# A change to a kernel

A Trainium2 kernel in raw Bass. Each change is traced through the code before it is run; then its result is given, and at the end why.

## The inputs

From the reference program:

~~~python
D_MODEL = 1024
BATCH = 1
SEQ = 256
DEPTH = 2
CTX_LEN = 256
GRID_W = 64
NORM_EPS = 1e-6
HY_WIDTH = 1024
HY_SHORT = 3
HY_EMB = 33
HY_BANDS = (HY_EMB - 1) // 2
HY_HIDDEN = 64
HY_TARGET = 1e-2
HY_SHORT_DECAY_PCT = 0.3
HY_LONG_DECAY_PCT = 1.5
ATT_HEADS = 8
ATT_KV_HEADS = 2
HEAD_DIM = 128
ATT_WIDTH = ATT_HEADS * HEAD_DIM
Q_BLOCK = 128
ROPE_THETA = 10000.0
EVEN_MIX = HY_WIDTH + ATT_WIDTH
EVEN_SPLITS = (3 * HY_WIDTH, HY_WIDTH, ATT_WIDTH, ATT_KV_HEADS * HEAD_DIM, ATT_KV_HEADS * HEAD_DIM, ATT_WIDTH)
EVEN_IN = sum(EVEN_SPLITS)
ML_HEADS = 8
ML_QK = 128
ML_V = 256
ML_WIDTH = ML_HEADS * ML_V
ML_CHUNK = 64
ML_SHORT = 3
ODD_SPLITS = (ML_HEADS * ML_QK, ML_HEADS * ML_QK, ML_WIDTH, ML_WIDTH, ML_WIDTH, 4 * ML_HEADS)
ODD_IN = sum(ODD_SPLITS)
N_EVEN = (DEPTH + 1) // 2
N_ODD = DEPTH // 2
MLA_HEADS = 8
MLA_Q_RANK = 256
MLA_KV_RANK = 128
MLA_NOPE = 64
MLA_ROPE = 32
MLA_V = 64
MOBA_HEADS = 8
MOBA_HEAD_DIM = 64
MOBA_BLOCK = 256
MOBA_TOPK = 3
RET_HEADS = 4
def setup_inputs(seed=0):
    out = dict(first_inputs(seed))
    for name, value in second_inputs(seed + 1).items():
        if name != "x":
            out[name + "_2"] = value
    return out
def setup_inputs(seed=0):
    import zlib
    import numpy as np
    out = dict(_drawn_inputs(seed))
    spreads = {}
    factors = {'g_post': 2.942,
     'e_conv_b': 4.243,
     'e_filt_freq': 6.403,
     'e_q_norm': 8.0,
     'e_k_norm': 8.0,
     'o_conv_b': 8.0,
     'o_head_norm': 3.843,
     'attn_norm_2': 3.288,
     'mla_q_norm_2': 8.0,
     'mla_kv_norm_2': 6.817,
     'ret_gn_w_2': 8.0,
     'ret_gn_b_2': 8.0,
     'final_norm_2': 7.47,
     'mlp_norm_2': 8.0}
    for name, (base, spread) in spreads.items():
        noise = np.random.default_rng([zlib.crc32(name.encode()), seed]).standard_normal(out[name].shape)
        drawn = base * np.exp(spread * noise) if base else spread * noise
        out[name] = jnp.asarray(drawn.astype(out[name].dtype))
    for name, factor in factors.items():
        out[name] = (out[name] * factor).astype(out[name].dtype)
    return out
~~~

## The kernel

This version passes the check below. Parts that the changes do not touch are left out, as marked.

~~~python
from contextlib import ExitStack, contextmanager
import math
import numpy as np
import concourse.bass as bass
from concourse import mybir
ALU = mybir.AluOpType
ACT = mybir.ActivationFunctionType
AX = mybir.AxisListType
F32 = mybir.dt.float32
F32R = mybir.dt.float32r
P = 128
D = 1024
KC = D // P
SEQ = 256
NT = 2 * SEQ // P
# ... lines 16 to 29 left out
BANK = 512
# ... lines 31 to 48 left out
class Chain:
    def __init__(self, sem):
        self.sem, self.n = sem, 0
# ... lines 52 to 55 left out
class Core:
    def __init__(self, nc, a, ctx):
# ... lines 58 to 62 left out
        self.cols = sb("cols", [P, NCOL])
        self.ident = sb("ident", [P, P])
# ... lines 65 to 69 left out
        self.ps = ctx.enter_context(nc.psum_tensor("psum", [P, 8, BANK], F32))
        keep = lambda name: ctx.enter_context(nc.semaphore(name))
# ... lines 72 to 78 left out
    def lasting(self, name):
        return self.ctx.enter_context(self.nc.semaphore(name))
# ... lines 81 to 88 left out
    def phase(self):
        old, self.old = self.old, self.fresh
        self.fresh = ([], ExitStack())
        with self.nc.Block() as block:
            if old[0]:
                @block.gpsimd
                def _(pool):
# ... lines 96 to 100 left out
        at = COL_AT[name] + i
        return self.cols[:, at:at + n]
class Split:
    def __init__(self, nc, c, name, shape):
        self.nc = nc
        self.lead = c.enter_context(nc.sbuf_tensor(name + "_lead", shape, F32R))
        self.rest = c.enter_context(nc.sbuf_tensor(name + "_rest", shape, F32R))
# ... lines 108 to 113 left out
class Joined(Split):
    def __init__(self, nc, c, name, shape):
        self.nc = nc
        self.pair = c.enter_context(nc.sbuf_tensor(name + "_pair", [shape[0], 2] + shape[1:], F32R))
        self.lead, self.rest = self.pair[:, 0], self.pair[:, 1]
# ... lines 119 to 127 left out
def weight_stream(a):
    halves, units, first = [], [], {}
# ... lines 130 to 137 left out
    def cols(name, w, starts, width=BANK, chunks=None):
# ... lines 139 to 148 left out
    def rows(name, w):
# ... lines 150 to 157 left out
    chunks = [(0, 4), (0, 5), (1, 0), (1, 1), (1, 2), (1, 3)]
# ... lines 159 to 174 left out
    for h, at in ((early, 0), (early, 1), (len(halves), 0), (len(halves), 1)):
# ... lines 176 to 205 left out
class Stream:
    RAW, BUF = 4, 4
    def __init__(self, core, keep):
        self.core = core
        self.halves, self.units, self.first = weight_stream(core.a)
# ... lines 211 to 217 left out
        for u, (h, _, _, _, _) in enumerate(self.units):
# ... lines 219 to 221 left out
        self.steps, self.before, self.signalled, self.held = {}, [0], 0, {}
# ... lines 223 to 242 left out
    def raw(self, u):
        h, at, k, n, _ = self.units[u]
        return self.slot(h)[:, at:at + k * n]
    def at(self, u):
        _, _, k, n, _ = self.units[u]
# ... lines 248 to 260 left out
    def parts(self, pe, u):
        pe.wait_ge(self.rest_ready, self.split_no[u] + 1)
        _, _, k, _, _ = self.units[u]
# ... lines 264 to 268 left out
        at = next(steps, None)
# ... lines 270 to 274 left out
        at = next(now[2], None)
# ... lines 276 to 279 left out
def run_stages(core, stages):
    nc = core.nc
    with core.phase() as block:
        @block.tensor
        def _(pe):
            merge(pe, [p for s in stages for p in s.tensor])
        @block.vector
        def _(dve):
            merge(dve, [p for s in stages for p in s.vector])
        @block.scalar
        def _(act):
            merge(act, [p for s in stages for p in s.scalar])
        @block.gpsimd
        def _(pool):
            merge(pool, [p for s in stages for p in s.gpsimd])
        @block.sync
        def _(sp):
            merge(sp, [p for s in stages for p in s.sync])
class Feed(Stage):
    def __init__(self, core, denses, raws=(), prime=None, offsets=(0.02, 0.3, 0.5), late=None, floor=None, rests_later=(), leads_later=()):
        self.core, self.raws, self.prime, self.offsets, self.rests_later, self.leads_later = core, raws, prime, offsets, dict(rests_later), dict(leads_later)
        late = late or (len(core.stream.units), 0)
        self.uses = sorted((u, at + (late[1] if u >= late[0] else 0)) for d in denses for it in d.items for u, at in zip(it.units, it.at))
        for u0, least in floor or ():
            self.uses = [(u, max(at, least) if u >= u0 else at) for u, at in self.uses]
        self.vector, self.scalar, self.sync = (self.rests,), (self.leads,), (self.loads,)
# ... lines 306 to 310 left out
        for u, at in self.uses:
            yield w.split_no[u] + w.BUF - 1, at
    def leads(self, act):
        for i, at in self.ahead():
# ... lines 315 to 317 left out
        for i, at in self.ahead():
# ... lines 319 to 321 left out
        w, free = self.core.stream, []
        for i, at in self.ahead():
# ... lines 324 to 330 left out
        for h, at, sem, value in sorted(free, key=lambda z: z[0]):
# ... lines 332 to 335 left out
class Item:
    def __init__(self, units, at, groups, src, act=None, dve=None, k0=0, ready=None, ready_k=None, first=0, joined=False, hold=2, sooner=0.0):
        self.units, self.at, self.groups, self.src, self.act, self.dve, self.k0, self.ready = units, at, groups, src, act, dve, k0, ready
        self.ready_k, self.first, self.joined, self.hold, self.sooner = ready_k, first, joined, hold, sooner
# ... lines 340 to 347 left out
class Dense(Stage):
    def __init__(self, core, tag, items, banks, free=None, outs_ready=None, prior=None):
        self.core, self.items, self.banks, self.free, self.outs_ready, self.prior = core, items, banks, free, outs_ready, prior
# ... lines 351 to 353 left out
        for it in items:
# ... lines 355 to 360 left out
            for g in range(G):
                self.last_step.append((it.units[-1], g - G + 1 - (it.hold - 1) * (g < it.first)))
                by_act, by_dve = bool(it.act and it.act(g)), bool(it.dve and it.dve(g))
# ... lines 364 to 434 left out
        for n, it, g, src, at in self.outs():
# ... lines 436 to 441 left out
    def dve_outs(self, dve):
        for n, it, g, src, at in self.outs():
            if self.way[n][1]:
                yield at + (0.25 if self.way[n][0] else 0)
                if self.dves[n] == 1 and self.outs_ready:
                    self.outs_ready(dve)
                dve.wait_ge(self.core.stream.chunk, self.product_at(n))
                if self.way[n][0]:
# ... lines 450 to 457 stand in the diff
        self.x_ready, self.squares = s("x_ready") if added else None, s("squares")
        self.meaned, self.rooted = (None, None) if squared else (s("meaned"), s("rooted"))
        self.rec_ready, self.turned, self.lead_out, self.ready = s("rec_ready"), s("turned"), s("lead_out"), s("h_ready")
        self.tensor, self.vector, self.scalar = (self.turn,), (self.adds, self.stats, self.rests), (self.roots, self.leads)
    def wait_ready(self, pe, q):
# ... lines 463 to 465 left out
    def place(self, k):
        if self.second is None:
            return self.t0 + 0.5 + 0.1 * k
        return self.t0 - 0.55 + 0.01 * k if k < 4 else self.second + 0.01 * k
    def adds(self, dve):
        if self.added:
            for n in range(2 * LT):
                yield self.t0 if self.second is None else self.t0 + (-1.0, -0.9, -0.3, -0.02)[n]
                add_bank(self.core, dve, self.added, n, self.x_ready)
    def stats(self, dve):
        core, nc, st = self.core, self.core.nc, self.scratch
        yield self.t0 + 2.0
        if self.added:
            dve.wait_ge(self.x_ready, 4)
        elif self.x_in:
            self.x_in(dve)
        core.dve_chain(dve, nc.vector.tensor_tensor_reduce(st["sq"][:, 1, :], core.x[:, 1, :], core.x[:, 1, :], 1.0 / D, EPS,
                                                           ALU.mult, ALU.add, st["mean"][:, 1:2]))
        dve.wait_ge(self.squares, 1)
        last = nc.vector.tensor_scalar(st["mean"][:, 0:1], st["ssq"], 1.0 / D, EPS, ALU.mult, ALU.add)
        if self.squared:
# ... lines 487 to 493 left out
    def roots(self, act):
        nc, st = self.core.nc, self.scratch
        yield self.t0 + 1.9
        if self.added:
            act.wait_ge(self.x_ready, 4)
        elif self.x_in:
            self.x_in(act)
        nc.scalar.activation(st["sq"][:, 0, :], self.core.x[:, 0, :], ACT.Square, accum_out=st["ssq"]).then_inc(self.squares, 1)
        if self.squared:
            return
        yield self.t0 + 2.9
        act.wait_ge(self.meaned, 1)
        nc.scalar.activation(st["root"], st["mean"], ACT.Sqrt).then_inc(self.rooted, 1)
    def turn(self, pe):
# ... lines 508 to 513 stand in the diff
                self.x_in(pe, k)
            if self.free:
                self.free(pe, k)
            for t in range(LT):
                at = k % 2 * SEQ + t * P
                mm = nc.tensor.transpose(ps[:, self.banks[k // 2], at:at + P], x[:, t, k * P:(k + 1) * P], self.core.ident[:])
# ... lines 520 to 522 left out
    def leads(self, act):
        nc = self.core.nc
        for k in range(KC):
            yield self.place(k) + 0.1
            act.wait_ge(self.turned, k - k % 2 + 2)
            nc.scalar.activation(self.into.lead[:, k, 0:SEQ], self.half(k), ACT.Identity,
                                 scale=self.gain(k)).then_inc(self.lead_out, 1)
    def rests(self, dve):
        nc = self.core.nc
        for k in range(KC):
            yield self.place(k) + (0.15 if self.second is None or k < 2 else 0.6 if k < 4 else 0.2)
            dve.wait_ge(self.lead_out, k - k % 2 + 2)
            nc.vector.scalar_tensor_tensor(out=self.into.rest[:, k, 0:SEQ], in0=self.half(k),
                                           scalar=self.gain(k), in1=self.into.lead[:, k, 0:SEQ].bitcast(F32),
                                           op0=ALU.mult, op1=ALU.subtract).then_inc(self.ready, 1)
def add_bank(core, dve, added, n, x_ready):
    nc, (banks, product_at, times) = core.nc, added
# ... lines 540 to 542 left out
    if times is None:
        nc.vector.tensor_tensor(xs, xs, core.ps[:, banks[n], :], ALU.add).then_inc(x_ready, 1)
    else:
        nc.vector.scalar_tensor_tensor(out=xs, in0=core.ps[:, banks[n], :], scalar=times[:, t:t + 1], in1=xs,
                                       op0=ALU.mult, op1=ALU.add).then_inc(x_ready, 1)
class Turn(Stage):
    def __init__(self, core, tag, blocks, times, banks, act=None, dve=None, ready=None, free=None, lags=(0.3, 0.6)):
        self.core, self.blocks, self.times, self.banks, self.act, self.dve, self.lags = core, blocks, times, banks, act, dve, lags
        self.ready, self.free = ready, free
        by_act, by_dve = [bool(act and act(n)) for n in range(len(blocks))], [bool(dve and dve(n)) for n in range(len(blocks))]
        self.turned = core.sem(tag + "turned")
        self.act_out = core.sem(tag + "act_out") if any(by_act) else None
        self.dve_out = core.sem(tag + "dve_out") if any(by_dve) else None
        self.way = list(zip(by_act, by_dve))
        self.acts = [sum(by_act[:n + 1]) for n in range(len(blocks))]
        self.dves = [sum(by_dve[:n + 1]) for n in range(len(blocks))]
        self.tensor, self.vector, self.scalar = (self.turns,), (self.dve_outs,), (self.act_outs,)
# ... lines 560 to 569 left out
    def bank(self, n, w):
# ... lines 571 to 573 left out
        nc, ps = self.core.nc, self.core.ps
# ... lines 575 to 586 left out
    def act_outs(self, act):
        for n, ins in enumerate(self.blocks):
            if self.way[n][0]:
                yield self.times[n] + self.lags[0]
                act.wait_ge(self.turned, n + 1)
                self.act(n)(act, self.bank(n, len(ins) * ins[0].shape[0])).then_inc(self.act_out, 1)
    def dve_outs(self, dve):
        for n, ins in enumerate(self.blocks):
            if self.way[n][1]:
# ... lines 596 to 599 left out
                self.dve(n)(dve, self.bank(n, len(ins) * ins[0].shape[0])).then_inc(self.dve_out, 1)
def row_bcast(a, name):
    at, n = ROW_AT[name]
    return a["rows"][at:at + n].partition_broadcast(P)
class FirstRoom:
    def __init__(self, core):
# ... lines 606 to 621 left out
class Filter(Stage):
    STEP = math.pi / (2 * SEQ)
    def __init__(self, core, room, banks, layers_at, taps_at, times, sums_at, last_at):
        self.core, self.room, self.banks, self.layers_at, self.taps_at, self.times, self.sums_at, self.last_at = core, room, banks, layers_at, taps_at, times, sums_at, last_at
# ... lines 626 to 646 left out
    def fetch(self, eng):
# ... lines 648 to 651 left out
        for i in range(2):
            rows = dft[i * SEQ:(i + 1) * SEQ, :].rearrange("(p e) n -> p (e n)", e=2).rearrange("p (q n) -> p q n", q=4)
            eng.dma_start(self.room.tabs[:, 2 * i:2 * i + 2].rearrange("p e h n -> p (e h) n"), rows[:, :, 0:P]).then_inc(self.dft_in, 16)
# ... lines 655 to 657 left out
        nc, ps = self.core.nc, self.core.ps
# ... lines 659 to 672 left out
    def bank(self, way, n):
# ... lines 674 to 685 left out
        core, nc, hd, link = self.core, self.core.nc, self.hd, self.core.dve_chain
# ... lines 687 to 756 left out
    def spectra(self, pe):
        for n, j, f in self.pieces():
# ... lines 759 to 765 left out
            for i in range(2):
                mm = self.core.nc.tensor.matmul(self.bank(1, n), self.room.tabs[:, 2 * i + e, h, :], self.filt[:, 2 * i + e, j * BANK:(j + 1) * BANK], start=(i == 0), stop=(i == 1))
# ... lines 768 to 779 left out
    def outs(self, dve):
        for n, j, f in self.pieces():
            yield self.times[n] + 1.2
            dve.wait_ge(self.F_done, n + 1)
            self.core.nc.vector.tensor_copy(self.room.F[:, f, j * BANK:(j + 1) * BANK], self.bank(1, n)).then_inc(self.F_out, 1)
# ... lines 785 to 788 left out
    def ends(self, dve):
        nc, F, link = self.core.nc, self.room.F, self.core.dve_chain
        for i, (dst, even, odd, op) in enumerate(((4, 0, 1, ALU.subtract), (0, 0, 1, ALU.add), (1, 2, 3, ALU.subtract), (2, 2, 3, ALU.add))):
            yield self.last_at + 0.4 * i
            if i == 0:
                dve.wait_ge(self.F_out, 8)
# ... lines 795 to 802 stand in the diff
        self.turn_at = turn_at or [at[2 * i + 1] + lags[1] for i in range(len(chunks))]
        self.copy_at = copy_at or [at[2 * i + 1] + lags[0] for i in range(len(chunks))]
        self.take_at = take_at or [z + lags[2] - lags[1] for z in self.turn_at]
        for u in units:
            core.stream.uses(u, 1)
        s = lambda n: core.sem(tag + n)
        self.rows_out, self.spread, self.summed = s("rows_out"), s("spread"), s("summed")
        self.mod_ready = s("mod_ready") if any(j < 4 for _, j in chunks) else None
        self.columns = core.small[:, 216:248]
        self.gate_i = max([i for i, z in enumerate(chunks) if z[1] == 5], default=len(chunks))
        self.gate_layer = chunks[self.gate_i][0] if self.gate_i < len(chunks) else None
        self.tensor, self.vector, self.scalar = (self.sums, self.turns), (self.dve_copies, self.takes), (self.copies,)
    def sums(self, pe):
        nc, ps, w, cond = self.core.nc, self.core.ps, self.core.stream, self.room.cond
        B = len(self.banks)
        for n, u in enumerate(self.units):
            i, r = n // 2, n % 2
            yield self.at[n]
            if n == 0:
# ... lines 822 to 827 stand in the diff
                mm = nc.tensor.matmul(ps[32 * c:32 * c + 32, self.banks[i % B], :], cond[:, 4 * r + c, :], z[:, c, :], start=(r == 0), stop=(r == 1))
            w.mark(mm, w.done_at(u))
    def copies(self, act):
        w = self.core.stream
        for i in range(len(self.chunks)):
            if i not in self.by_dve:
                yield self.copy_at[i]
                act.wait_ge(w.chunk, w.done_at(self.units[2 * i + 1]))
                if i >= len(self.rows):
                    act.wait_ge(self.spread, i - len(self.rows) + 1)
                self.core.nc.scalar.activation(self.rows[i % len(self.rows)], self.core.ps[:, self.banks[i % len(self.banks)], :], ACT.Copy).then_inc(self.rows_out, 1)
    def dve_copies(self, dve):
        w = self.core.stream
        for i in self.by_dve:
            yield self.copy_at[i]
            dve.wait_ge(w.chunk, w.done_at(self.units[2 * i + 1]))
            if i >= len(self.rows):
                dve.wait_ge(self.spread, i - len(self.rows) + 1)
            self.core.nc.vector.tensor_copy(self.rows[i % len(self.rows)], self.core.ps[:, self.banks[i % len(self.banks)], :]).then_inc(self.rows_out, 1)
# ... lines 847 to 850 left out
    def rows_at(self):
        return self.turn_at[self.gate_i] + 0.7
    def turns(self, pe):
        nc, ps, bank = self.core.nc, self.core.ps, self.spread_bank[0]
        for i, (l, j) in enumerate(self.chunks):
# ... lines 856 to 864 left out
            if i == self.gate_i:
# ... lines 866 to 868 left out
                nc.tensor.transpose(ps[0:KC * n, bank, 0:P], self.core.gate[:, 32 + KC * g:32 + KC * (g + n)], self.core.ident[:]).then_inc(self.spread, 1)
    def takes(self, dve):
        core, nc, ps, link = self.core, self.core.nc, self.core.ps, self.core.dve_chain
        for i, (l, j) in enumerate(self.chunks):
# ... lines 873 to 877 left out
            if i == self.gate_i:
# ... lines 879 to 881 left out
                nc.vector.tensor_copy(self.gate_out, ps[0:KC * (2 - l), self.spread_bank[0], 0:P]).then_inc(self.summed, 1)
# ... lines 883 to 892 left out
    def gate_columns(self, dve, l):
        core, nc = self.core, self.core.nc
        dve.wait_ge(self.summed, self.gate_i + 1)
        sums = core.gate[:, 56:72].rearrange("p (k s) -> p k s", s=2)
        bias, gain = core.gate[:, KC * l:KC * l + KC], core.gate[:, KC * (2 + l):KC * (3 + l)]
# ... lines 898 to 902 left out
class GateConstants(Stage):
    def __init__(self, core, rows, bank, at, loaded, free):
        self.core, self.rows, self.bank, self.at, self.loaded, self.free = core, rows, bank, at, loaded, free
        self.turned = core.sem("gc_turned")
        self.tensor, self.vector = (self.turns,), (self.outs,)
    def turns(self, pe):
# ... lines 909 to 911 left out
        self.core.nc.tensor.transpose(self.core.ps[:, self.bank, 0:4 * KC], self.rows, self.core.ident[0:4 * KC, 0:4 * KC]).then_inc(self.turned, 1)
# ... lines 913 to 916 left out
class Enter(Stage):
    def __init__(self, core, room, filt, mods):
        self.core, self.room, self.filt, self.mods = core, room, filt, mods
        self.turn_at = [-11.1, -10.8, -9.2, -8.9, -2.8, -2.5, -0.9, -0.6]
        self.idle = [(-24.5, 7), (-23.2, 10)]
        s = lambda n: core.sem("in_" + n)
        self.consts, self.x_in, self.cond_ready = s("consts"), (s("x"), s("ctx")), s("cond")
        self.squares, self.meaned, self.rooted, self.scaled = s("squares"), s("meaned"), s("rooted"), s("scaled")
        self.turned, self.h_out, self.ready = s("turned"), s("h_out"), s("h_ready")
        st = core.small
        self.ssq, self.mean, self.root, self.rec = (st[:, 4 * i:4 * i + 4] for i in range(4))
# ... lines 928 to 931 left out
    def load(self, sp):
        core, a = self.core, self.core.a
# ... lines 934 to 938 left out
        for i, (name, at) in enumerate((("x", 0), ("ctx", LT))):
            sp.dma_start(core.x[:, at:at + LT, :], a[name][0].rearrange("(t p) d -> p t d", p=P)).then_inc(self.x_in[i], 16)
    def begin(self, act):
        core, a = self.core, self.core.a
        yield -60
        act.dma_start(core.cols[:], a["cols"]).then_inc(self.consts, 16)
        act.dma_start(core.ident[:], a["ident"]).then_inc(self.consts, 16)
        act.wait_ge(self.consts, 32)
    def busy(self, pe):
        for at, n in self.idle:
# ... lines 949 to 957 left out
    def conds(self, act):
# ... lines 959 to 964 left out
    def stats(self, act):
        core, nc = self.core, self.core.nc
        for t in range(NT):
            yield -16.0 + 0.05 * t
            act.wait_ge(self.x_in[t // LT], 16)
# ... lines 970 to 974 left out
    def norms(self, dve):
        core, nc = self.core, self.core.nc
        yield -14.95
        dve.wait_ge(self.squares, 1)
        nc.vector.tensor_scalar(self.mean, self.ssq, 1.0 / D, EPS, ALU.mult, ALU.add).then_inc(self.meaned, 1)
# ... lines 980 to 984 left out
    def turns(self, pe):
        nc, ps, x = self.core.nc, self.core.ps, self.core.x
        for k in range(KC):
# ... lines 988 to 990 left out
            if k >= 2:
                pe.wait_ge(self.h_out, 2 * k - 2)
# ... lines 993 to 995 left out
    def leads(self, act):
        nc, ps, mod = self.core.nc, self.core.ps, self.core.mod
        for k in range(KC):
# ... lines 999 to 1004 left out
            for s in range(2):
                nc.scalar.activation(self.h32[:, k % 2, s * SEQ:(s + 1) * SEQ], ps[:, 6 + k % 2, s * SEQ:(s + 1) * SEQ], ACT.Identity,
                                     scale=mod[:, 0, 1, k, s:s + 1], bias=mod[:, 0, 0, k, s:s + 1]).then_inc(self.h_out, 1)
    def rests(self, dve):
        core, h = self.core, self.room.h
        for k in range(KC):
            yield self.turn_at[k] + 0.3
            dve.wait_ge(self.h_out, 2 * k + 2)
# ... lines 1013 to 1016 left out
class Rotary(Stage):
    def __init__(self, core, room, dense, kv_done, q_done, at):
        self.core, self.room, self.dense, self.kv_done, self.q_done, self.at = core, room, dense, kv_done, q_done, at
        s = lambda n: core.sem("ro_" + n)
        self.tabs_in, self.folded, self.squared, self.summed = core.lasting("rope_in"), s("folded"), s("squared"), s("summed")
        self.meaned, self.rooted, self.ready, self.scales = s("meaned"), s("rooted"), s("ready"), s("scales")
        st = core.small
        self.ssq, self.root, self.rec = (st[:, 16 + 40 * i:56 + 40 * i] for i in range(3))
        self.qs, self.nqs = st[:, 136:168], st[:, 168:200]
        self.gcol = st[:, 200:202]
        self.base, self.gains = room.F[:, 4, 0:512].rearrange("p (t n) -> p t n", t=LT), room.F[:, 4, 512:768]
        self.fold = [room.qs[:, 2048 + 512 * i:2560 + 512 * i].rearrange("p (t n) -> p t n", t=LT) for i in range(2)]
        self.vector, self.scalar, self.gpsimd = (self.folds, self.sums, self.spins), (self.squares, self.roots), (self.fetch,)
        self.done = 0
# ... lines 1031 to 1090 left out
        core, nc, r, link = self.core, self.core.nc, self.room, self.core.dve_chain
# ... lines 1092 to 1120 left out
class Attention(Stage):
    def __init__(self, core, tag, room, rotary, banks, start, step, out_of):
        self.core, self.room, self.rotary, self.banks, self.start, self.step, self.out_of = core, room, rotary, banks, start, step, out_of
        self.jobs = [(n, t) for n in range(HEADS) for t in range(NT)]
        s = lambda n: core.sem(tag + n)
        self.scored, self.negmax, self.exped, self.prob_ready = s("scored"), s("negmax"), s("exped"), s("prob_ready")
        self.turned, self.probT_ready, self.valued, self.out_done = s("turned"), s("probT_ready"), s("valued"), s("out_done")
        self.prob = room.xs[:, 0:1536].rearrange("p (i n) -> p i n", i=3)
        self.probT = room.xs[:, 1536:2560].rearrange("p (i n) -> p i n", i=2)
        st = core.small
        self.top, self.ntop, self.tot = (st[:, 16 + 32 * i:48 + 32 * i] for i in range(3))
        self.tensor = (self.scores, self.turns, self.values)
        self.vector, self.scalar = (self.maxima, self.norms, self.outs), (self.exps, self.copies)
# ... lines 1134 to 1143 left out
        for j, at in self.times(0):
# ... lines 1145 to 1152 left out
        nc, ps = self.core.nc, self.core.ps
        for j, at in self.times(0.4):
# ... lines 1155 to 1160 left out
        nc, ps = self.core.nc, self.core.ps
        for j, at in self.times(0.8):
# ... lines 1163 to 1171 left out
        for j, at in self.times(1.3):
# ... lines 1173 to 1178 left out
        nc, ps = self.core.nc, self.core.ps
        for j, at in self.times(1.8):
# ... lines 1181 to 1188 left out
        nc, ps = self.core.nc, self.core.ps
        for j, at in self.times(2.1):
# ... lines 1191 to 1197 left out
        nc, ps = self.core.nc, self.core.ps
        for j, at in self.times(2.7):
# ... lines 1200 to 1210 left out
        for j, at in self.times(3.1):
# ... lines 1212 to 1218 left out
    S = dst.shape[1] // SEQ
    d, u = (z.rearrange("p (s t) -> p s t", s=S) for z in (dst, src))
    core.dve_chain(dve, nc.vector.scalar_tensor_tensor(out=d[:, :, 1:], in0=u[:, :, :SEQ - 1], scalar=w0,
                                                       in1=d[:, :, 1:], op0=ALU.mult, op1=ALU.add))
    return nc.vector.scalar_tensor_tensor(out=d[:, :, :SEQ - 1], in0=u[:, :, 1:], scalar=w2,
                                          in1=d[:, :, :SEQ - 1], op0=ALU.mult, op1=ALU.add)
class LongConv(Stage):
    def __init__(self, core, room, att, dense, gT, x0T, X, gtok, Y, T2, snorm, banks, start, step):
        self.core, self.room, self.att, self.dense, self.gT, self.x0T, self.X = core, room, att, dense, gT, x0T, X
        self.gtok, self.Y, self.T2, self.snorm, self.banks, self.start, self.step = gtok, Y, T2, snorm, banks, start, step
        s = lambda n: core.sem("lc_" + n)
        self.turned, self.tok_ready, self.tabs_turned, self.tabs_ready = s("turned"), s("tok_ready"), s("tabs_turned"), s("tabs_ready")
        self.spect, self.copied, self.read, self.made, self.folded = s("spect"), s("copied"), s("read"), s("made"), s("folded")
        self.back, self.scaled, self.mixed = s("back"), s("scaled"), s("mixed")
        self.rounds = [(s, j) for s in range(2) for j in range(2)]
        self.tensor, self.vector, self.scalar = (
            (self.tables, self.turns, self.spectra, self.inverse), (self.sums, self.products, self.folds, self.mixes), (self.tables_back, self.tokens, self.copies, self.scales))
# ... lines 1236 to 1253 left out
        nc, ps = self.core.nc, self.core.ps
        for n, s, t, q, at in self.halves(0):
# ... lines 1256 to 1268 left out
        for n, s, t, q, at in self.halves(0.3):
# ... lines 1270 to 1275 left out
        nc, ps = self.core.nc, self.core.ps
# ... lines 1277 to 1309 left out
    def products(self, dve):
        nc, X, T2 = self.core.nc, self.X, self.T2
        Y = [self.Y[:, i, :] for i in range(4)]
# ... lines 1313 to 1335 left out
    def folds(self, dve):
        Y = self.Y
# ... lines 1338 to 1344 left out
        nc, ps = self.core.nc, self.core.ps
# ... lines 1346 to 1371 left out
        core, nc, link = self.core, self.core.nc, self.core.dve_chain
# ... lines 1373 to 1381 left out
class Rolling:
    def __init__(self, split):
        self.split = split
    def parts(self, at):
        return self.split.parts((at[0], at[1] % KC, at[2]))
class SourceSplit(Stage):
    def __init__(self, core, tag, source, split, units, at, ahead, free):
        self.core, self.source, self.split, self.units, self.at, self.ahead, self.free = core, source, split, units, at, ahead, free
        self.lead_out, self.ready = core.sem(tag + "lead_out"), core.sem(tag + "ready")
        self.scalar, self.vector = (self.leads,), (self.rests,)
# ... lines 1392 to 1406 left out
class Residual(Stage):
    def __init__(self, core, tag, dense, tiles, gate_of, st, junk, tmp, places, x_in=None, by_pool=(), parts=1):
        self.core, self.dense, self.tiles, self.gate_of, self.junk, self.tmp, self.places, self.x_in = core, dense, tiles, gate_of, junk, tmp, places, x_in
        self.by_pool, self.parts = by_pool, parts
        self.ssq, self.mean, self.root, self.rec = (st[:, tiles * i:tiles * (i + 1)] for i in range(4))
        s = lambda n: core.sem(tag + n)
        self.squared, self.meaned, self.rooted, self.read, self.x_ready = s("squared"), s("meaned"), s("rooted"), s("read"), s("x_ready")
        self.vector, self.scalar, self.gpsimd = (self.means, self.products, self.adds), (self.squares, self.roots), (self.pool_adds,)
    def bank(self, t):
# ... lines 1416 to 1473 left out
class OddNorm(Stage):
    def __init__(self, core, residual, h, xn, h32, st, places, turn_at):
        self.core, self.residual, self.h, self.xn, self.h32, self.places, self.turn_at = core, residual, h, xn, h32, places, turn_at
        self.ssq, self.mean, self.root, self.rec = (st[:, 4 * i:4 * i + 4] for i in range(4))
        s = lambda n: core.sem("on_" + n)
        self.squared, self.meaned, self.rooted, self.scaled = s("squared"), s("meaned"), s("rooted"), s("scaled")
        self.turned, self.h_out, self.ready = s("turned"), s("h_out"), s("ready")
        self.tensor, self.vector, self.scalar = (self.turns,), (self.means, self.norms, self.rests), (self.stats, self.roots, self.context_norms, self.leads)
# ... lines 1482 to 1492 left out
    def means(self, dve):
        for t in range(NT):
            yield self.places[t][1] - (0.05 if t < LT else 0.53)
            dve.wait_ge(self.squared, t + 1)
            self.core.nc.vector.tensor_scalar(self.mean[:, t:t + 1], self.ssq[:, t:t + 1], 1.0 / D, EPS, ALU.mult, ALU.add).then_inc(self.meaned, 1)
# ... lines 1498 to 1517 left out
    def turns(self, pe):
        nc, ps = self.core.nc, self.core.ps
        for n, s, k, at in self.blocks(0):
            yield at
            if k == 0:
                pe.wait_ge(self.scaled, 2 * s + 2)
                pe.wait_ge(self.residual.read, 2)
            if n >= 2:
                pe.wait_ge(self.h_out, n - 1)
# ... lines 1527 to 1529 left out
    def leads(self, act):
        nc, ps, mod = self.core.nc, self.core.ps, self.core.mod
        for n, s, k, at in self.blocks(0.1):
# ... lines 1533 to 1536 left out
            nc.scalar.activation(self.h32[:, n % 4, :], ps[:, 2 * (k % 2), 0:SEQ], ACT.Identity,
                                 scale=mod[:, 1, 1, k, s:s + 1], bias=mod[:, 1, 0, k, s:s + 1]).then_inc(self.h_out, 1)
    def rests(self, dve):
        for n, s, k, at in self.blocks(0.2):
            yield at
            dve.wait_ge(self.h_out, n + 1)
# ... lines 1543 to 1549 left out
def even_layer(core, room):
# ... lines 1551 to 1557 left out
    mods0 = Mods(core, "m0_", r, [(0, 0), (0, 2), (0, 1), (0, 3)], range(u, u + 8), [-20.6, -18.1, -15.6, -15.0, -10.5, -9.9, -7.0, -6.4],
                 (r.qs[:, 4608:5120],), (4,), (5,), lambda pe: enter.wait_rows(pe), lambda pe: None, lags=(0.65, 2.0, 2.3), by_dve=(0, 1), turn_at=(-14.3, -13.2, -7.3, -4.4),
                 copy_at=(-17.45, -14.98, -9.25, -5.75), take_at=(-15.0, -14.7, -7.0, -4.1))
# ... lines 1561 to 1591 left out
    def second_free(pe):
        pe.wait_ge(mods0.rows_out, 4)
        pe.wait_ge(enter.h_out, 2 * KC)
# ... lines 1595 to 1600 left out
    def fetch_gates(pool):
        yield -4.0
        pool.dma_start(gate_consts.rows, a["rows"][0:4 * KC * P].rearrange("(r p) -> r p", p=P)).then_inc(gates_in, 16)
# ... lines 1604 to 1617 left out
    def take_head(n):
        h, gain = order[n], rotary.gcol[:, n < 2:(n < 2) + 1]
# ... lines 1620 to 1622 left out
        def by_dve(dve, src):
# ... lines 1624 to 1662 left out
    X = [z[:, i * BANK:(i + 1) * BANK] for z in (r.F[:, 3, :], r.qk[:, 4096:5120]) for i in range(2)]
# ... lines 1664 to 1681 left out
    x_in = core.sem("x_in_again")
    def reload(act):
        yield 65.1
        act.wait_ge(conv.mixed, 16)
        act.dma_start(core.x[:, 0:LT, :], a["x"][0].rearrange("(t p) d -> p t d", p=P)).then_inc(x_in, 16)
        act.dma_start(core.x[:, LT:NT, :], a["ctx"][0].rearrange("(t p) d -> p t d", p=P)).then_inc(x_in, 16)
    D = 64.0
    where = span(range(u, u + 16), D, 2.0)
# ... lines 1690 to 1700 left out
    source = SourceSplit(core, "eo_", lambda b: core.hT[:, b, :] if b < KC else x0T[:, b - KC, :], r.h, where["units"], where["at"], 4.0, source_free)
    dense = Dense(core, "e_out_", [Item(**where, groups=[("tokens", t, j * BANK, (j + 1) * BANK) for t in range(NT) for j in range(2)],
                                        src=Rolling(r.h), ready=source.wait_ready, first=4, hold=3)], range(8), prior=banks_free)
    odd = OddRoom(core)
    st = core.small
# ... lines 1706 to 1712 stand in the diff
        yield D + 2.0
        act.wait_ge(conds, 1)
        for s, name in enumerate(("c", "c_ctx")):
            nc.scalar.activation(r.cond[:, :, s], col(name, 0, KC), ACT.Silu).then_inc(conds, 1)
    def fetch_gate(pool):
        yield D
        pool.wait_ge(conv.mixed, 16)
        nc.gpsimd.memset(r.cond[:], 0.0).then_inc(conds, 1)
        yield D + 39.9
# ... lines 1722 to 1725 left out
    def gates_there(dve):
        yield D + 28.55
        dve.wait_ge(gates_in, 16 * 4)
    norm = OddNorm(core, res, odd.h, r.hs.rearrange("p (t d) -> p t d", t=NT), r.qs[:, 4096:5120].rearrange("p (i n) -> p i n", i=4),
                   st[:, 16:32], [tuple(D + z for z in row) for row in ((29.6, 29.8, 29.9), (29.9, 30.2, 30.3), (35.5, 37.1, 37.35, 37.4), (36.35, 37.12, 37.37, 37.42))], ((D + 32.5, 0.15), (D + 38.9, 0.27)))
    qk = odd_queries(core, odd, norm, D + 33.2, lambda pe, n: pe.wait_ge(res.read, 3 + n // 2))
    run_stages(core, [dense1, att, conv, dense, source, res, norm, mods2, qk, Feed(core, (dense1, dense, qk), (mods2,), floor=((where["units"][-2], D + 31.6), (where["units"][-1], D + 33.0)), rests_later=[(stream.split_no[first["o_q2"] + 2], 1.2), (stream.split_no[first["o_q2"] + 3], 0.2), (stream.split_no[first["o_k"]], 1.0)], leads_later=[(stream.split_no[first["o_k"]], 1.0)]),
                      Program(scalar=(reload, cond_again), vector=(gates_there,), gpsimd=(fetch_gate,))])
    return odd
class HeadFeatures:
    def __init__(self, split, first):
        self.split, self.first = split, first
# ... lines 1738 to 1745 left out
class OddRoom:
    def __init__(self, core):
# ... lines 1748 to 1777 left out
def odd_queries(core, odd, norm, at, prior):
# ... lines 1779 to 1786 left out
    for names, chan0, dst, width, dt in (("o_q", "o_q2"), 0, odd.qT, SEQ, 1.06), (("o_k", "o_k2"), 8, odd.kT, 2 * SEQ, 2.0):
        act_out, dve_out = out_of(dst, chan0)
        s = 0 if width == SEQ else 1
        for i in range(2):
            u = first[names[i]]
            items.append(Item(**span(range(u, u + 4), at, dt), groups=[("features", m, 0, width) for m in range(4)], src=odd.h,
                              act=lambda g, i=i, f=act_out: f(4 * i + g), dve=lambda g, i=i, f=dve_out: f(4 * i + g),
                              ready_k=(lambda pe, k, s=s: norm.wait_ready(pe, s, k)) if i == 0 else None, first=2 if width == SEQ else 0, sooner=0.2 if width == SEQ else 0.0))
            at += 4 * dt
    return Dense(core, "o_qk_", items, (4, 5, 6, 7), prior=prior)
class MlstmGates(Stage):
    def __init__(self, core, odd, at, banks):
        self.core, self.odd, self.at, self.banks = core, odd, at, banks
        s = lambda n: core.sem("mg_" + n)
        self.fetched, self.zeroed, self.split = core.lasting("gate_tables_in"), s("zeroed"), s("split")
        self.products, self.logged, self.abs_ready, self.cum_ready = s("products"), s("logged"), s("abs_ready"), s("cum_ready")
        self.turned, self.done = s("turned"), s("done")
        self.tot = core.small[0:40, 80:82]
        self.tensor, self.vector, self.scalar, self.gpsimd = (self.sums, self.turn), (self.splits, self.chain), (self.leads, self.logs), (self.fetch,)
# ... lines 1806 to 1836 left out
    def chain(self, dve):
        core, nc, ps, g, link = self.core, self.core.nc, self.core.ps, self.odd.scratch, self.core.dve_chain
        I, FG, LF, T, CUM, ONE = range(6)
# ... lines 1840 to 1886 left out
class Mlstm(Stage):
    def __init__(self, core, odd, gates, dense, taps_done, banks, starts, step):
        self.core, self.odd, self.gates, self.dense, self.taps_done, self.banks, self.starts, self.step = core, odd, gates, dense, taps_done, banks, starts, step
        s = lambda n: core.sem("ml_" + n)
        self.spread_in = [core.lasting(f"spread_in{i}") for i in range(2)]
        self.negmax, self.decayed, self.floored, self.scored = s("negmax"), s("decayed"), s("floored"), s("scored")
        self.mixed, self.turned, self.WT_ready, self.valued, self.out_done, self.squared = s("mixed"), s("turned"), s("WT_ready"), s("valued"), s("out_done"), s("squared")
        self.tensor = (self.scores, self.turns, self.values)
        self.vector, self.scalar, self.gpsimd = (self.maxima, self.mixes, self.outs), (self.decays, self.copies, self.squares), (self.spreads,)
# ... lines 1896 to 2012 left out
class HeadNorm(Stage):
    def __init__(self, core, odd, heads, dense, starts):
        self.core, self.odd, self.heads, self.dense, self.starts = core, odd, heads, dense, starts
        s = lambda n: core.sem("hn_" + n)
        self.gain_in, self.gained, self.meaned, self.rooted, self.scaled = core.lasting("head_gain_in"), s("gained"), s("meaned"), s("rooted"), s("scaled")
        self.vector, self.scalar, self.gpsimd = (self.gains, self.means, self.scales), (self.roots,), (self.fetch,)
# ... lines 2019 to 2061 left out
def odd_layer(core, odd):
# ... lines 2063 to 2068 left out
        def free(eng):
            if i >= 2 and g < 2:
                eng.wait_ge(heads.valued, 4 * (i - 1))
# ... lines 2072 to 2098 left out
    norm = HeadNorm(core, odd, heads, dense, [at + 8.6 for at in starts])
# ... lines 2100 to 2116 left out
    res = Residual(core, "or_", out, LT, [2, 2], core.small[:, 64:72], core.hT[:, 0:2, :].rearrange("p k t -> p (k t)"),
# ... lines 2118 to 2125 left out
class OddEnd:
    def __init__(self, stages, denses, heads, residual, at):
        self.stages, self.denses, self.heads, self.residual, self.at = stages, denses, heads, residual, at
# ... lines 2129 to 2132 left out
    def x_ready(self, eng, k=KC - 1):
# ... lines 2134 to 2154 left out
class CausalAttention(Stage):
    def __init__(self, core, tag, heads, scale, mask, prob, probT, stat, oT, block0, banks, start, step, ready, free):
        self.core, self.heads, self.scale, self.mask, self.prob, self.probT, self.oT, self.block0 = core, heads, scale, mask, prob, probT, oT, block0
        self.banks, self.start, self.step, self.ready, self.free = banks, start, step, ready, free
        self.top, self.ntop, self.tot, self.rec = stat
        s = lambda n: core.sem(tag + n)
        self.scored, self.negmax, self.exped, self.prob_ready, self.turned = s("scored"), s("negmax"), s("exped"), s("prob_ready"), s("turned")
        self.probT_ready, self.valued, self.lead_out, self.out_done = s("probT_ready"), s("valued"), s("lead_out"), s("out_done")
        self.tensor = (self.scores, self.turns, self.values)
        self.vector, self.scalar = (self.maxima, self.norms, self.rests), (self.exps, self.copies, self.leads)
# ... lines 2165 to 2171 left out
    def scores(self, pe):
        nc, ps = self.core.nc, self.core.ps
        for j, at in self.pairs(0):
# ... lines 2175 to 2180 left out
            for t, (lo, hi) in enumerate(((0, P), (P, 3 * P))):
                for i in range(2):
                    q, k, _ = self.heads[2 * j + i]
# ... lines 2184 to 2263 left out
class Retention(Stage):
    def __init__(self, core, tag, rT, rv, decay, sc, out, banks, start, step, ready, free, decay_ready):
        self.decay_ready = decay_ready
        self.core, self.rT, self.rv, self.decay, self.sc, self.out = core, rT, rv, decay, sc, out
        self.banks, self.start, self.step, self.ready, self.free = banks, start, step, ready, free
        s = lambda n: core.sem(tag + n)
        self.scored, self.decayed, self.valued, self.out_done = s("scored"), s("decayed"), s("valued"), s("out_done")
        self.tensor, self.vector = (self.scores, self.values), (self.decays, self.outs)
# ... lines 2272 to 2321 left out
class Program(Stage):
    def __init__(self, tensor=(), vector=(), scalar=(), gpsimd=(), sync=()):
        self.tensor, self.vector, self.scalar, self.gpsimd, self.sync = tensor, vector, scalar, gpsimd, sync
class Part:
    def __init__(self, lead, rest):
        self.lead, self.rest = lead, rest
    def parts(self, at):
        return self.lead[at], self.rest[at]
class Room:
    def __init__(self, core, c):
# ... lines 2332 to 2376 left out
def second_block(core, out, odd_end):
    with ExitStack() as c:
        room = Room(core, c)
        added = None
        for l in range(DEPTH):
            added = second_layer(core, room, out, l, added, None if l else odd_end)
def second_layer(core, room, result, l, added, odd_end):
    nc, a, ps, first, col = core.nc, core.a, core.ps, core.stream.first, core.col
    T = f"b{l}_"
# ... lines 2386 to 2396 left out
        return dict(units=list(range(u, u + n)), at=[at + dt * i for i in range(n + 1)])
    t0 = odd_end.at + 3.8 if odd_end else 0.0
    def norm_free(pe, k):
        if k == 0:
            odd_end.turn_free(pe)
# ... lines 2402 to 2408 stand in the diff
                          ready=norm1.wait_ready if i == 0 else None))
        u, at = u + 4, at + 4.0
    items.append(Item(**span(u, 4, at, 0.85), groups=toks(IN2_FIRST), src=r.h, **shared(lambda t: r.lr[:, t, :])))
    u, at = u + 4, at + 3.4
# ... lines 2413 to 2421 left out
    def fetch(pool):
        yield t0 - 8.0
        if l == 0:
            odd_end.tables_free(pool)
# ... lines 2426 to 2448 left out
    moba_turn = Turn(core, T + "bt_", blocks, [t0 + z for z in (7.0, 7.4, 11.0, 11.4)], (3, 4),
                     free=lambda pe: pe.wait_ge(odd_end.residual.read, 2 * LT) if odd_end else None,
# ... lines 2451 to 2603 left out
    def gn_affine(pool):
# ... lines 2605 to 2610 left out
        step = lambda t, z, op: nc.gpsimd.tensor_tensor(ret_out[:, t, :], ret_out[:, t, :], z, op)
# ... lines 2612 to 2682 left out
    norm2 = Turned(core, T + "n2_", at, lambda k: col(f"mn{l}", k), r.h, r.norm, r.rec2, (2, 7, 3, 4), ((0, 1, 5, 6), wo.product_at, None),
                   squared=True, second=at + 0.5)
    at += 0.05
    items = []
    squared, up_ready = core.sem(T + "squared"), core.sem(T + "up_ready")
# ... lines 2688 to 2731 left out
class Finish(Stage):
    def __init__(self, core, room, product_at, banks, times, out, at):
        self.core, self.room, self.product_at, self.banks, self.by, self.result, self.at = core, room, product_at, banks, times, out, at
        s = lambda n: core.sem("f_" + n)
        self.x_ready, self.squared, self.meaned, self.rooted, self.gained, self.ready = s("x_ready"), s("squared"), s("meaned"), s("rooted"), s("gained"), s("ready")
        st = core.small
        self.ssq, self.part, self.mean, self.root, self.rec = st[:, 24:28], st[:, 28:30], st[:, 30:32], st[:, 32:34], st[:, 34:36]
        self.rec_ready, self.first_ready = s("rec_ready"), s("first_ready")
        self.vector, self.scalar, self.sync = (self.adds, self.means, self.gains, self.recs, self.scales), (self.squares, self.roots, self.first_scale, self.third_store), (self.stores,)
# ... lines 2741 to 2934 left out
~~~

## The check

Each version is built for the chip and then run in the instruction-level simulator with its race detector on. The run must end, and the outputs must be finite and agree with the reference within bounds. A version can fail by a data race, a semaphore race, a deadlock, NaN or inf, wrong values, a read of memory that it has not written, or a refusal by the build. The simulator fills memory that was never written with NaN and refuses most reads of bytes that still belong to an earlier tile.

## Change 1, to the kernel above

~~~diff
--- before.py
+++ after.py
@@ -450,8 +450,8 @@
                     dve.wait_ge(self.act_read, self.acts[n])
                 it.dve(g)(dve, src).then_inc(self.dve_read, 1)
 class Turned(Stage):
-    def __init__(self, core, tag, at, gain, into, scratch, rec, banks, added=None, squared=False, x_in=None, free=None, second=None):
-        self.second = second
+    def __init__(self, core, tag, at, gain, into, scratch, rec, banks, added=None, squared=False, x_in=None, free=None, second=None, busy=0):
+        self.second, self.busy = second, busy
         self.squared, self.x_in, self.free = squared, x_in, free
         self.core, self.t0, self.gain, self.into, self.scratch, self.rec, self.banks, self.added = core, at, gain, into, scratch, rec, banks, added
         s = lambda n: core.sem(tag + n)
@@ -508,6 +508,10 @@
         nc, ps, x = self.core.nc, self.core.ps, self.core.x
         for k in range(KC):
             yield self.place(k)
+            if self.busy and k == 0:
+                if self.free:
+                    self.free(pe, k)
+                keep_busy(self.core, self.banks[0], self.busy)
             if self.added and k % 4 == 0:
                 pe.wait_ge(self.x_ready, k // 2 + 2)
             elif self.x_in and k % 4 == 0:
@@ -795,8 +799,12 @@
             last = nc.vector.tensor_tensor(F[:, dst, :], F[:, even, :], F[:, odd, :], op)
             if i < 3:
                 link(dve, last)
+def keep_busy(core, bank, n):
+    for _ in range(n):
+        core.nc.tensor.matmul(core.ps[:, bank, SEQ:2 * SEQ], core.ident[:], core.cols[:, 0:SEQ], start=True, stop=True)
 class Mods(Stage):
-    def __init__(self, core, tag, room, chunks, units, at, rows, banks, spread_bank, ready, free, lags=(0.3, 0.65, 1.0), by_dve=(), turn_at=None, copy_at=None, take_at=None):
+    def __init__(self, core, tag, room, chunks, units, at, rows, banks, spread_bank, ready, free, lags=(0.3, 0.65, 1.0), by_dve=(), turn_at=None, copy_at=None, take_at=None, busy=None):
+        self.busy = busy or {}
         self.core, self.room, self.chunks, self.units, self.at = core, room, chunks, units, at
         self.rows, self.banks, self.spread_bank, self.ready, self.free = rows, banks, spread_bank, ready, free
         self.lags, self.by_dve = lags, by_dve
@@ -822,6 +830,8 @@
                 self.ready(pe)
             if r == 0 and i >= B:
                 pe.wait_ge(self.rows_out, i - B + 1)
+            if n in self.busy:
+                keep_busy(self.core, *self.busy[n])
             w.wait_landed(pe, w.units[u][0])
             z = w.raw(u).rearrange("p (k n) -> p k n", k=4)
             for c in range(4):
@@ -1706,7 +1716,7 @@
     res = Residual(core, "er_", dense, NT, [0, 0, 1, 1], st[:, 0:16], r.qk[:, 2048:3072], (r.qk[:, 3072:4096], r.qk[:, 4096:5120]),
                    [tuple(D + z for z in row) for row in ((28.6, 28.7, 28.9, 29.1), (28.8, 29.0, 29.3, 29.4), (31.5, 31.8, 32.0, 35.3), (32.62, 32.78, 32.8, 35.6))], x_in=lambda eng: eng.wait_ge(x_in, 32))
     mods2 = Mods(core, "m2_", r, [(1, 4), (1, 5)], range(first["mod1g"], first["mod1g"] + 4), [D + z for z in (32.1, 32.2, 32.7, 32.75)], (r.qs[:, 2560:3072], r.qs[:, 3072:3584]), (1, 3), (1,),
-                 lambda pe: (pe.wait_ge(conds, 3), pe.wait_ge(res.read, 2)), lambda pe: None, lags=(1.4, 5.9, 6.2), take_at=(D + 37.62, D + 37.9))
+                 lambda pe: (pe.wait_ge(conds, 3), pe.wait_ge(res.read, 2)), lambda pe: None, lags=(1.4, 5.9, 6.2), take_at=(D + 37.62, D + 37.9), busy={3: (0, 9)})
     mods2.gate_out = core.ga[0:KC, 2, P:2 * P]
     conds = core.sem("conds")
     def cond_again(act):
@@ -2402,7 +2412,7 @@
         if k in (2, 4, 6):
             decay_turn.wait_out(pe, (1, 2, 0)[k // 2 - 1])
     norm1 = Turned(core, T + "n1_", t0 - 2.5, lambda k: col(f"an{l}", k), r.h, r.norm, r.rec, (3, 4, 5, 6) if l else (5, 6, 7, 4), added,
-                   x_in=odd_end.x_ready if odd_end else None, free=norm_free if odd_end else None)
+                   x_in=odd_end.x_ready if odd_end else None, free=norm_free if odd_end else None, busy=4 if odd_end else 3)
     items, u, at = [], first[f"moba{l}"], t0
     for i, dst in enumerate((r.mqk[:, 0], r.mqk[:, 1], r.mv[:])):
         items.append(Item(**span(u, 4, at, 1.0), groups=toks(BANK), src=r.h, **shared(lambda t, d=dst: d[:, t, :]),
~~~

### Trace

1. Hunks in order.
 - `Turned.__init__` gains `busy=0`.
 - `Turned.turn`, at k == 0, calls `self.free(pe, 0)`, then `keep_busy` on `self.banks[0]`, ahead of the `x_ready`/`x_in` wait. The old `free` call stays.
 - `keep_busy` issues n matmuls into `core.ps[:, bank, 256:512]` from `ident` and `cols[:, 0:256]`, with start and stop set and no increment.
 - `Mods` gains `busy`. `sums` calls `keep_busy(core, *busy[n])` after the `ready` and `rows_out` waits and before `wait_landed`.
 - `mods2` gets `busy={3: (0, 9)}`: bank 0, nine matmuls, at n = 3.
 - `norm1` gets `busy=4` in layer 0 of the second block and 3 in layer 1.

2. Are the operands legal? The stationary operand is `ident[:]`, [128, 128] F32 in SBUF. The moving operand is `cols[:, 0:SEQ]`, [128, 256] F32. The output is [128, 256] fp32 in PSUM, 1 KiB per partition, inside one 2 KiB bank. TensorE writes PSUM only, so the destination is legal. `NCOL` is in a left-out line, so the extent of at least 256 columns cannot be confirmed in print.

3. Are `ident` and `cols` written? `begin` loads both whole and runs `act.wait_ge(self.consts, 32)`. One wait covers both DMAs, so `cols` has landed whenever `ident` has. Every new call sits in the later part of `even_layer` or in the second block, after PE work that depends on ACT output. Unwritten columns are not a concern from these lines.

4. Can the start flag spoil an accumulation? The Trainium skill's PSUM page says `first_mm` clears has_written bits over the whole bank on the written quadrants, leaving the data alone. An open group in the same bank would lose its sum. At mods2 n = 3 the mods groups are in `self.banks` = (1, 3): n = 2, 3 give i = 1, bank 3. Bank 0 holds only `OddNorm` transposes, which accumulate nothing. In `turn`, the bank receives only transposes afterwards. No sum is lost on the printed lines.

5. `norm1`, layer 0. `free` is `norm_free`; at k = 0 it calls `odd_end.turn_free(pe)`, then three later banks wait on `decay_turn` at k = 2, 4, 6. Banks are (5, 6, 7, 4), so k = 0 concerns bank 5, which is the bank `keep_busy` uses. The repeated wait on the second call is harmless if it is a plain wait. The body of `turn_free` is left out, as is whether it leaned on the earlier `x_in` wait. The next writes to bank 5, `at = k % 2 * SEQ + t * P`, come from the same engine, and matmuls complete in program order. The bank's readers wait for `turned` at least 2, after all of them.

6. `norm1`, layer 1. `free` is None, so bank 3 is written before `pe.wait_ge(self.x_ready, 2)`. Does that expose an older reader of bank 3? `t0` is 0.0 and the place is -2.5 + 0.5 = -2.0. Bank 3's last reader and the banks in `added` are in left-out lines. In `norm2` the `added` banks (0, 1, 5, 6) are disjoint from (2, 7, 3, 4), but that does not show the layer 1 tuple. This spot stays open.

7. `mods2`, n = 3. The earlier waits are `conds` 3 and `res.read` 2, taken at n == 0. Dense uses `range(8)` with groups over t, j, so tile 0 is plausibly in banks 0 and 1; the bank mapping is not printed. The `res.read` wait is the same one that `OddNorm.turns` uses before writing bank 0. So the residual's reads are dealt with as well as for those transposes.

8. Who else uses bank 0 around D + 32.75? `OddNorm` has `turn_at` (D + 32.5, 0.15). Its ACT lead reads `ps[:, 2 * (k % 2), 0:SEQ]`, so k = 0 is bank 0, k = 1 bank 2, k = 2 bank 0. With `blocks` giving start plus 0.15 k (its body is left out), the PE order is: block 0 at 32.5, block 1 at 32.65, mods n = 2 at 32.7, the nine matmuls at 32.75, mods n = 3, block 2 at 32.8.

9. Do the bytes overlap? The transposes and ACT use columns 0 to 255; `keep_busy` writes 256 to 511. They are disjoint. But the PSUM page states that two engines in one bank and 32-partition quadrant collide at any address, disjoint columns included. Both accesses cover all four quadrants. So order has to come from a wait.

10. Which wait orders ACT's block 0 read of bank 0 before the nine matmuls? `OddNorm.turns` has `if n >= 2: pe.wait_ge(self.h_out, n - 1)`. For block 2 this is `h_out` at least 1, the completion of that read, but it comes after the nine matmuls in PE order. Blocks 0 and 1 take no `h_out` wait. In `sums`, `if r == 0 and i >= B` does not fire: n = 2 gives i = 1, B = 2, and n = 3 has r = 1. `wait_landed` for n = 2 concerns a weight DMA; its body is left out, yet its name and argument concern the landed half, not `h_out`. For n = 3 it follows `keep_busy`. No printed line closes this pair.

11. Could time alone keep them apart? ACT may start once block 0 has been transposed; PE meanwhile does block 1 and the four 512-column matmuls of n = 2. The read might be over by then, but that is queue timing, not an order, and ACT also has other work merged into its queue.

12. Does the kernel otherwise guard by bank? In `Turned.rests` DVE waits `lead_out` at least `k - k % 2 + 2`, although its own data need only k + 1. For k = 0 that is 2, which keeps DVE off the bank until ACT has read both halves. `leads` waits likewise for both transposed halves. These waits are bank guards, and the new access in bank 0 has no counterpart.

13. Deadlock and semaphore risk: `keep_busy` adds no increment, and the added `free` wait stands in front of one already required at the same k. The counts for `turned`, `rows_out` and `chunk` do not change. Values: nothing reads columns 256 to 511 of bank 0 on the printed lines before a new write.

14. Weighing: the strongest finding is the PE write to bank 0 with no order against ACT's read of that bank for `OddNorm` block 0, a PSUM bank conflict with disjoint bytes. Layer 1's early write to bank 3 is a weaker, unseen possibility. The forecast is a data race of the bank kind, with real doubt, since the bytes are disjoint and the timing may separate the two.

Verdict before the run: it fails with a data race (chance of passing: 42 in 100).

### Result

The version failed with a data race.

~~~text
PsumBankConflict: PSUM bank conflict (core 0): Activation READ(psum) and the earlier PE WRITE(psum) both use PSUM bank 0, partitions 0-31, and nothing orders them: the earlier instruction is PE instruction #2239 and engine Activation is only synchronized with PE instructions through #2227.
Prior Instruction I-3650 :  PE Matmult out=[dt.float32@psum_set+256:[[4096, 128], [1, 256]]] in=[dt.float32@cols_set:[[275, 128], [1, 256]], dt.float32@ident_set:[[128, 128], [1, 128]]] start_tensor_calc=True stop_tensor_calc=True tile_size=(128, 128) tile_position=(0, 0) 
Current Instruction I-5798 : ACT Activation wait:S[on_turned]>=1 out=[dt.float32@e_qT_set+4096:[[5120, 128], [1, 256]]] in=[dt.float32@psum_set:[[4096, 128], [1, 256]], dt.float32@mod_set+32:[[64, 128], [1, 1]], dt.float32@mod_set+48:[[64, 128], [1, 1]], 0] func=ActivationFunctionType.Identity  update:S[on_h_out]++1
~~~

## Trying a fix

Step 10 found it: I-3650, PE #2239, is a `busy={3: (0, 9)}` filler; I-5798's `on_turned` wait reaches only #2227. Fillers need a bank no engine reads: bank 3 before n = 2 opens it, already free through `res.read`, without another wait.

~~~diff
--- before.py
+++ after.py
@@ -1717,5 +1717,5 @@
                    [tuple(D + z for z in row) for row in ((28.6, 28.7, 28.9, 29.1), (28.8, 29.0, 29.3, 29.4), (31.5, 31.8, 32.0, 35.3), (32.62, 32.78, 32.8, 35.6))], x_in=lambda eng: eng.wait_ge(x_in, 32))
     mods2 = Mods(core, "m2_", r, [(1, 4), (1, 5)], range(first["mod1g"], first["mod1g"] + 4), [D + z for z in (32.1, 32.2, 32.7, 32.75)], (r.qs[:, 2560:3072], r.qs[:, 3072:3584]), (1, 3), (1,),
-                 lambda pe: (pe.wait_ge(conds, 3), pe.wait_ge(res.read, 2)), lambda pe: None, lags=(1.4, 5.9, 6.2), take_at=(D + 37.62, D + 37.9), busy={3: (0, 9)})
+                 lambda pe: (pe.wait_ge(conds, 3), pe.wait_ge(res.read, 2)), lambda pe: None, lags=(1.4, 5.9, 6.2), take_at=(D + 37.62, D + 37.9), busy={2: (3, 9)})
     mods2.gate_out = core.ga[0:KC, 2, P:2 * P]
     conds = core.sem("conds")
~~~

Bank 3 is what n = 2 writes next on PE, and four `start` matmuls then overwrite all 128 partitions and 512 columns, so no filler value or flag survives. ACT reads it only after n = 3. `OddNorm` keeps banks 0 and 2. No count or space changes. The main risk is a fault hidden behind this one: the `norm1` fillers, above all layer 1's bank 3 write ahead of `x_ready`, rest on left-out readers. Chance of passing: 80 in 100.

The patched version passed the check.

The pass, in simulation with no chip run, confirms that moving the fillers cures the fault without adding order. It gives up the fillers between n = 2 and n = 3: they now run before n = 2's `wait_landed`. "Fillers need a bank no engine reads" is too strong: ACT's `copies` read bank 3 later, and an ordered bank also serves. That `res.read` frees bank 3 rests on the left-out `Residual.bank`, though n = 2 already relied on it.

## Why change 1 failed

The deciding rule is on the Trainium skill's PSUM page: two engines in one bank and 32-partition quadrant collide even at disjoint columns. Before the change, the next printed PE write to bank 0 after block 0 was block 2's, behind `pe.wait_ge(self.h_out, n - 1)`, that is 1.

On a chip (not run), an overlap would raise `PSUM_COLLISION` and could give ACT wrong data; nothing in the failing version prevents it.

The trace in hindsight. Step 10 decided it, with steps 8 and 9 setting up the pair.

Step 8's order used the left-out body of `blocks`, and step 10 took `wait_landed` by its name; the message bears out that nothing orders the pair. Steps 5 and 6 left `turn_free` and the early bank 3 write open. The patched version keeps both `norm1` bursts, so the checker found no conflict there. The doubt in steps 11 and 14 that timing might separate the accesses does not help, because the checker asks for an order.

To carry over. When filler matmuls are added to keep TensorE busy, take every other engine's access to that PSUM bank in the same quadrants, disjoint columns included, and find its order against the fillers. An access that should come first needs a wait that stands before the first filler in the PE queue, not one that follows it; an access that should come later must wait, directly or through other waits, for the last filler or for PE work after it. A bank that the next group is about to open may already have that wait.
